# A change to a kernel

A Trainium2 kernel in raw Bass. Each change is traced through the code before it is run; then its result is given, and at the end why.

## The inputs

From the reference program:

~~~python
D_MODEL = 1024
BATCH = 1
SEQ = 256
DEPTH = 2
GRID_W = 64
CTX_LEN = 256
ROPE_THETA = 10000.0
NORM_EPS = 1e-6
NEG_INF = -1e30
BLOCK = 128
WINDOW = 128
A_HEADS = 8
A_KV_HEADS = 2
A_HEAD_DIM = 64
B_HEADS = 4
B_QK_DIM = 64
B_V_DIM = 2 * B_QK_DIM
A_Q_W = A_HEADS * A_HEAD_DIM
A_KV_W = A_KV_HEADS * A_HEAD_DIM
B_QK_W = B_HEADS * 2 * B_QK_DIM
B_V_W = B_HEADS * B_V_DIM
AB_Q_W = A_Q_W + B_QK_W
AB_IN_W = AB_Q_W + 2 * A_KV_W + B_QK_W + B_V_W
AB_OUT_W = A_Q_W + B_V_W
C_HEADS = 16
C_Q_LORA = 384
C_KV_LORA = 256
C_NOPE = 64
C_ROPE = 32
C_V = 64
C_IN_W = C_Q_LORA + C_KV_LORA + C_ROPE
C_OUT_W = C_HEADS * C_V
FFN_HIDDEN = ((8 * D_MODEL + 3 * 256 - 1) // (3 * 256)) * 256
N_EVEN = (DEPTH + 1) // 2
N_ODD = DEPTH // 2
F32 = jnp.float32
DEPTH_2 = 1
HGRN_HEADS = 4
HGRN_DK = 128
HGRN_DV = 128
HGRN_WIDTH = HGRN_HEADS * HGRN_DK
HGRN_CHUNK = 64
SGU_GROUPS = 4
SGU_CHUNK = 128
SGU_WIDTH = 512
SGU_GROUP_DIM = SGU_WIDTH // SGU_GROUPS
N_EXPERTS = 16
EXPERT_FF = 2048
def setup_inputs(seed=0):
    out = dict(first_inputs(seed))
    for name, value in second_inputs(seed + 1).items():
        if name != "x":
            out[name + "_2"] = value
    return out
def setup_inputs(seed=0):
    import zlib
    import numpy as np
    out = dict(_drawn_inputs(seed))
    spreads = {}
    factors = {'ab_sink': 8.0,
     'diff_lambda': 2.82,
     'diff_subln_g': 2.972,
     'mla_q_norm_g': 8.0,
     'mla_kv_norm_g': 3.647,
     'ctx_2': 6.524,
     'c_ctx_2': 8.0,
     'ada_b_2': 2.875,
     'norm_mix_w_2': 3.489,
     'norm_ffn_w_2': 3.742,
     'hgrn_lb_logits_2': 8.0,
     'hgrn_norm_w_2': 8.0,
     'sgu_norm_w_2': 6.056,
     'sgu_b_2': 6.521}
    for name, (base, spread) in spreads.items():
        noise = np.random.default_rng([zlib.crc32(name.encode()), seed]).standard_normal(out[name].shape)
        drawn = base * np.exp(spread * noise) if base else spread * noise
        out[name] = jnp.asarray(drawn.astype(out[name].dtype))
    for name, factor in factors.items():
        out[name] = (out[name] * factor).astype(out[name].dtype)
    return out
~~~

## The kernel

This version passes the check below. Parts that the changes do not touch are left out, as marked.

~~~python
import math
from contextlib import ExitStack
import concourse.bass as bass
import numpy as np
from concourse import mybir
ALU = mybir.AluOpType
ACT = mybir.ActivationFunctionType
F32 = mybir.dt.float32
U8 = mybir.dt.uint8
AX_X = mybir.AxisListType.X
P = 128
D = 1024
# ... lines 13 to 23 left out
FFN = ((8 * D + 3 * 256 - 1) // (3 * 256)) * 256
KF = FFN // P
CH, QL, KVL, NOPE, ROPE, CV = 16, 384, 256, 64, 32, 64
CQK = NOPE + ROPE
LAM_INIT = 0.8 - 0.6 * math.exp(0.0)
HH = 4
# ... lines 30 to 33 left out
SLOTS = 7
SPARE = 3
SLOT = 4096
# ... lines 37 to 41 left out
for _n, _w in (("ident", 128), ("ones", 128), ("eps", 1), ("perm_c", 128), ("cos_c", 256), ("sin_c", 256),
# ... lines 43 to 56 left out
def tables():
# ... lines 58 to 61 left out
    put("ident", np.eye(P, dtype=np.float32))
# ... lines 63 to 94 left out
    for s in LEVELS:
        m.append(((j // (2 * s)) == (i // (2 * s))) & ((j // s) % 2 != (i // s) % 2))
# ... lines 97 to 110 left out
        self.sem, self.planned = sem, 0
# ... lines 112 to 115 left out
def build(nc, A, tab_f, tab_m, vrows, out):
    es = ExitStack()
    with es:
        def sb(name, shape, dt=F32):
            return es.enter_context(nc.sbuf_tensor(name, shape, dt))
        def sem(name):
            return es.enter_context(nc.semaphore(name))
        ring = sb("ring", [P, SLOTS, SLOT])
        X = sb("X", [P, KD, T2])
        H = sb("H", [P, KD, T2])
# ... lines 126 to 129 left out
        MOD = sb("MOD", [P, 3, 48, 2])
# ... lines 131 to 133 left out
        SC = sb("SC", [P, KD, 2, 32])
# ... lines 135 to 139 left out
        RTR = sb("RTR", [P, 72])
        RWA = sb("RWA", [P, KD, NE])
        LBIAS = sb("LBIAS", [P, 1])
        ps = es.enter_context(nc.psum_tensor("ps", [P, BANKS, 512], F32))
# ... lines 144 to 148 left out
        ident, ones = ft("ident"), ft("ones")
        FREED = FTAB[:, FT["perm_ab"][0]:FT["perm_ab"][0] + 1024]
        def ar(off, *dims):
            n = int(np.prod(dims))
            a = AR[:, off:off + n]
            if len(dims) == 1:
                return a
            names = "abc"[:len(dims)]
            return a.rearrange(f"p ({' '.join(names)}) -> p {' '.join(names)}", **dict(zip(names, dims)))
        small_loaded = sem("small_loaded")
# ... lines 159 to 164 stand in the diff
        dve_step, act_step = sem("dve_step"), sem("act_step")
        cond_ready = sem("cond_ready")
        fg_ready = sem("fg_ready")
        sums_ready = sem("sums_ready")
        left_ready = sem("left_ready")
# ... lines 170 to 208 left out
        o_ready = Signal(sem("o_ready"))
        lat_ready = Signal(sem("lat_ready"))
        logf_ready = Signal(sem("logf_ready"))
        four_ready = Signal(sem("four_ready"))
# ... lines 213 to 221 stand in the diff
                last_in[s] = len(jobs)
            else:
                s = SLOTS + spare
                after.append(-1)
            slot_of.append(s)
            job_at[label] = len(jobs)
            jobs.append(dmas)
        SPARE_OF = {("gu", 0, 5 + i): i for i in range(SPARE)}
        SPARE_AT = [[ar(9216 + 2048 * kk, 4, 2, TX) for kk in range(2)], [ar(3072 + 2048 * kk, 4, 2, TX) for kk in range(2)],
                    [a[:, :, TX:T2].rearrange("p (t a) n -> p t a n", t=4) for a in (H, X)]]
        def rows(w, r0, r1, c0, c1):
            k, n = (r1 - r0) // P, c1 - c0
            return (lambda s: ring[:, s, 0:k * n].rearrange("p (k n) -> p k n", k=k),
                    w[r0:r1, c0:c1].rearrange("(k p) n -> p k n", p=P))
        def runs(w, r0, r1):
# ... lines 237 to 247 stand in the diff
                def dst(half):
                    return lambda s: ring[:, s, :].rearrange("p (k g n) -> p k g n", k=KD, g=2)[:, :, half, :]
# ... lines 250 to 269 stand in the diff
        def by_part(w, k, heads, h0, width, parts):
            for at, c0, c1 in parts:
                n = heads * (c1 - c0)
                yield (lambda s, at=at, n=n: ring[:, s, at + k * n:at + (k + 1) * n].rearrange("p (h c) -> p h c", h=heads),
                       w[k * P:(k + 1) * P, :].rearrange("p (h c) -> p h c", c=width)[:, h0:h0 + heads, c0:c1])
        for i in range(2):
            job(("wq_b", i), *(d for k in range(3) for d in
                               by_part(A["mla_wq_b"][0], k, 8, 8 * i, CQK, ((0, 0, NOPE), (1536, NOPE, CQK)))))
        job("wkv_b", *(d for k in range(2) for d in
                       by_part(A["mla_wkv_b"][0], k, CH, 0, NOPE + CV, ((0, 0, NOPE), (2048, NOPE, NOPE + CV)))))
        for i in range(2):
            job(("mla_out", i), rows(A["mla_w_out"][0], 0, D, i * 512, (i + 1) * 512))
        job("in2_ctx", rows(A["w_in_2"][0], 0, D, 512, 1024))
        job("in2_ctx1", rows(A["w_in_2"][0], 0, D, 1024, 1280))
        ffn_jobs(1)
        for i in range(11):
            c = [512, 1024, 0, 1536, 2048, 2560, 3072, 3584, 4096, 4608, 5120][i]
            job(("in2", i), rows(A["w_in_2"][0], 0, D, c, c + 512))
        job("branch_a", rows(A["w_branch_a_2"][0], 0, 512, 0, D))
        job("branch_b", rows(A["w_branch_b_2"][0], 0, 512, 0, D))
        for i in range(2):
            job(("out2", i), rows(A["w_out_2"][0], 0, D, i * 512, (i + 1) * 512))
        for e in range(NE):
            for i in range(8):
                w = A[("expert_w_gate_2", "expert_w_up_2")[i // 4]][0, e]
                part = w[(i % 4) * 256:(i % 4 + 1) * 256, :]
                if ("gu", e, i) in SPARE_OF:
                    n = SPARE_OF["gu", e, i]
                    job(("gu", e, i), *((lambda s, n=n, kk=kk: SPARE_AT[n][kk].rearrange("p t a n -> p (t a) n"),
                                         part.rearrange("(p k) (t n) -> p k t n", k=2, t=8)[:, kk, :, :]) for kk in range(2)),
                        spare=n)
                else:
                    job(("gu", e, i), runs(w, (i % 4) * 256, (i % 4 + 1) * 256))
            for i in range(4):
                w = A["expert_w_down_2"][0, e]
                if (e, i) == (NE - 1, 3):
                    job(("dn", e, i), *((lambda s, cc=cc: ring[:, s, cc * D:(cc + 1) * D],
                                         w[i * 512:(i + 1) * 512, :].rearrange("(p k) n -> p k n", k=4)[:, cc, :]) for cc in range(4)))
                else:
                    job(("dn", e, i), runs(w, i * 512, (i + 1) * 512))
        loads = [0] * (SLOTS + SPARE)
        loaded_at = []
        for j, dmas in enumerate(jobs):
            loads[slot_of[j]] += len(dmas)
            loaded_at.append(16 * loads[slot_of[j]])
        place, takes = {}, [0] * BANKS
        owed = [0]
        def take(pe, key, fixed=False):
            b = BANKS - 1 if fixed else sum(n for n in takes[:TURN]) % TURN
            use = takes[b]
            takes[b] += 1
            place[key] = (b, use + 1)
            if use:
                pe.wait_ge(bank_free[b], use)
            return b
        def mm(out_, lhsT, rhs, start, stop, full=None):
            m = nc.tensor.matmul(out_, lhsT=lhsT, rhs=rhs, start=start, stop=stop)
            if full is not None:
                m.then_inc(bank_full[full], 1)
            elif owed[0]:
                m.then_inc(weights_used, 1)
                owed[0] -= 1
            return m
        def weights(pe, label):
            j = job_at[label]
            pe.wait_ge(slot_loaded[slot_of[j]], loaded_at[j])
            return ring[:, slot_of[j], :]
        def gate_up(pe, e, i):
            n = SPARE_OF.get(("gu", e, i))
            if n is None:
                w = weights(pe, ("gu", e, i)).rearrange("p (k n) -> p k n", k=2)
                return lambda kk, t: w[:, kk, t * 512:(t + 1) * 512]
            pe.wait_ge(slot_loaded[SLOTS + n], loaded_at[job_at["gu", e, i]])
            return lambda kk, t: SPARE_AT[n][kk][:, t, :, :]
# ... lines 344 to 353 left out
        def pe_dense(pe, key, w, col, H_, T, K=KD, M=P, pre=None, between=None):
            b = take(pe, key)
            for k in range(K):
                if pre is not None:
                    pre.ready(pe, k)
                mm(ps[0:M, b, 0:T], w[:, k, col:col + M], H_[:, k, 0:T], k == 0, k == K - 1,
# ... lines 360 to 365 left out
            def step(self, ins):
                self.n += 1
                ins.then_inc(self.own, 1)
                self.eng.wait_ge(self.own, self.n)
            def mark(self, ins, sig, value):
                s = sig.sem if isinstance(sig, Signal) else sig
                ins.then_inc(s, 1)
                self.eng.wait_ge(s, value)
            def free(self, ins, key):
                b, use = place[key]
                ins.then_inc(bank_free[b], 1)
                self.eng.wait_ge(bank_free[b], use)
        V = nc.vector
        S = nc.scalar
# ... lines 380 to 385 left out
        def pe_vectors(pe):
            pe.wait_ge(small_loaded, SMALL)
            for i in range(3):
                b = take(pe, ("vec", i))
                nc.tensor.transpose(ps[:, b, 0:P], VROW[:, i, :], ident).then_inc(bank_full[b], 1)
        def dve_vectors(c):
            c.step(V.memset(SC[:], 0.0))
# ... lines 393 to 396 left out
        def act_cond(c):
            c.eng.wait_ge(vec_ready, 1)
            for i, n in enumerate(("c", "c_ctx", "c_2", "c_ctx_2")):
                ins = S.activation(SC[:, :, i // 2, i % 2], vec(n, 0, 8), ACT.Silu)
# ... lines 401 to 418 left out
        def dve_lam(c):
# ... lines 420 to 422 left out
            c.step(V.tensor_tensor(LB[:, 3, :], LB[:, 1, :], LB[:, 2, :], ALU.add))
            c.step(V.reciprocal(LB[:, 4, :], LB[:, 3, :]))
            c.step(V.tensor_tensor(LB[:, 0, :], LB[:, 1, :], LB[:, 4, :], ALU.mult))
            c.step(V.tensor_scalar(LB[:, 5, :], LB[:, 0, :], -1.0, 1.0, ALU.mult, ALU.add))
        ADA = ar(9728, 3, 512)
        def pe_ada_job(pe, l, n):
            g, i = n // 4, n % 4
            if i == 0:
                take(pe, ("ada", l, g), fixed=True)
            b = place[("ada", l, g)][0]
            w = weights(pe, ("ada", l, n)).rearrange("p (k n) -> p k n", k=2)
            for kk in range(2):
                k = 2 * i + kk
                for j in range(4):
# ... lines 437 to 451 stand in the diff
            dst = MOD[:, l, 16 * g:16 * g + 16, :].rearrange("p (j i) s -> p j i s", j=4)
            c.free(V.tensor_copy(dst, src), ("adaT", l, g))
        def dve_mods(c, l, lo=0, hi=6):
            n = 8 * (hi - lo)
            bias = vec(f"ada_b{l}", 8 * lo, n).unsqueeze(2).broadcast_to([P, n, 2])
            c.step(V.tensor_tensor(MOD[:, l, 8 * lo:8 * hi, :], MOD[:, l, 8 * lo:8 * hi, :], bias, ALU.add))
            for w in range(2):
                if lo <= 3 * w + 1 < hi:
                    g = vec("norm_g", (l * 4 + 2 * w) * 8, 8) if l < 2 else vec(("norm_mix", "norm_ffn")[w], 0, 8)
                    c.step(V.scalar_tensor_tensor(out=AMP[:, l, w, :, :], in0=MOD[:, l, 24 * w + 8:24 * w + 16, :],
                                                  scalar=1.0, in1=g.unsqueeze(2).broadcast_to([P, 8, 2]),
                                                  op0=ALU.add, op1=ALU.mult))
                if l < 2 and lo <= 3 * w + 2 < hi:
                    g = vec("norm_g", (l * 4 + 2 * w + 1) * 8, 8).unsqueeze(2).broadcast_to([P, 8, 2])
                    c.step(V.tensor_tensor(GATE[:, l, w, :, :], MOD[:, l, 24 * w + 16:24 * w + 24, :], g, ALU.mult))
        def pe_adaln0(pe):
            pe.wait_ge(cond_ready, 1)
            for n in range(4):
                pe_ada_job(pe, 0, n)
            pe_ada_turn(pe, 0, 0)
        def dve_adaln0(c):
            dve_ada_rows(c, 0, 0)
# ... lines 474 to 493 stand in the diff
                for t in range(tcs):
                    if k == 0:
                        ready(pe, t)
                    m = nc.tensor.transpose(ps[:, b, t * P:(t + 1) * P], at(t, k), ident)
                m.then_inc(bank_full[b], 1)
# ... lines 499 to 506 left out
        def pe_sums(pe, key, chunks, sq, T, wait):
            b = take(pe, key)
            for k in range(chunks):
                wait(pe, k)
                mm(ps[:, b, 0:T], ones, sq(k), k == 0, k == chunks - 1, b if k == chunks - 1 else None)
        def act_rstd(c, key, base, width, T, dst, sig=rstd_ready):
            b = full_of(c.eng, key)
            c.free(S.activation(dst, ps[:, b, 0:T], ACT.Ln, scale=1.0 / width, bias=ft("eps")), key)
            c.mark(S.activation(dst, dst, ACT.Exp, scale=-0.5), sig, base + 1)
        class Pre:
# ... lines 517 to 524 left out
            def act(self, c, wait):
                act_squares(c, self.sq, KD, lambda k: X[:, k, 0:self.T], self.squares, wait)
                act_rstd(c, ("sum", self.name), self.rs, D, self.T, RS[:, 0:self.T])
# ... lines 528 to 534 left out
            def pe(self, pe):
                pe_sums(pe, ("sum", self.name), KD, self.squares, self.T,
# ... lines 537 to 550 left out
        class PartPre:
            def __init__(self, name, l, w, part):
                self.name, self.l, self.w, self.part, self.t = (name, part), l, w, part, HALF[part]
                self.sq = part_squares[part].plan(KD)
                self.sum = part_sum[part].plan(1)
# ... lines 556 to 560 left out
            def act_rs(self, c):
                act_rstd(c, ("sum", self.name), self.rs, D, TX, RS[:, self.t], part_rstd[self.part])
# ... lines 563 to 567 left out
            def pe(self, pe):
                b = take(pe, ("sum", self.name))
                pe.wait_ge(part_sum[self.part].sem, self.sum + 1)
                mm(ps[:, b, 0:TX], ones, H[:, 0, self.t], True, True, b)
            def ready(self, pe, k):
                pe.wait_ge(part_h[self.part].sem, self.h + k + 1)
            def dve_fold(self, c, k):
                c.eng.wait_ge(part_squares[self.part].sem, self.sq + k + 1)
                ins = V.tensor_tensor(H[:, 0, self.t], H[:, 0, self.t], H[:, k, self.t], ALU.add)
                (c.step(ins) if k < KD - 1 else c.mark(ins, part_sum[self.part], self.sum + 1))
# ... lines 578 to 584 left out
        class PartPost:
            def __init__(self, name, l, w, part, Y, SQ, split=0):
# ... lines 587 to 589 left out
                self.sum = part_sum[part].plan(1)
# ... lines 591 to 600 left out
            def act_rs(self, c):
                act_rstd(c, ("sum", (self.name, self.part)), self.rs, D, TX, RS[:, self.t], part_rstd[self.part])
            def pe(self, pe):
                b = take(pe, ("sum", (self.name, self.part)))
                pe.wait_ge(part_sum[self.part].sem, self.sum + 1)
                mm(ps[:, b, 0:TX], ones, self.SQ(0)[:, self.t], True, True, b)
            def dve_fold(self, c, k):
                c.eng.wait_ge(part_squares[self.part].sem, self.sq + k + 1)
                ins = V.tensor_tensor(self.SQ(0)[:, self.t], self.SQ(0)[:, self.t], self.SQ(k)[:, self.t], ALU.add)
                (c.step(ins) if k < KD - 1 else c.mark(ins, part_sum[self.part], self.sum + 1))
            def dve_add(self, c, k):
                freed(c.eng, self.key(k))
                c.step(V.tensor_tensor(self.Y(k)[:, self.t], self.Y(k)[:, self.t], RS[:, self.t], ALU.mult))
                c.mark(V.tensor_tensor(X[:, k, self.t], X[:, k, self.t], self.Y(k)[:, self.t], ALU.add), part_x[self.part],
# ... lines 615 to 638 left out
        class Attention:
# ... lines 640 to 644 left out
            def pe_scores(self, pe, i):
                g = self.groups[i]
                banks = [take(pe, ("s", g.key, m)) for m in range(2)]
                for b, (q, k) in zip(banks, g.maps):
                    mm(ps[:, b, 0:g.nk], q, k, True, True, b)
            def pe_turn(self, pe, i):
                g = self.groups[i]
                for u in range(len(g.vals)):
                    b = take(pe, ("t", g.key, u))
                    pe.wait_ge(probs_ready.sem, self.prob[i] + u + 1)
                    for j in range(g.nk // P):
                        m = nc.tensor.transpose(ps[:, b, j * P:(j + 1) * P], PR[:, i % 2, u, j * P:(j + 1) * P], ident)
                    m.then_inc(bank_full[b], 1)
            def pe_values(self, pe, i):
# ... lines 659 to 663 left out
                for j in range(kc):
                    for u in range(n):
                        mm(ps[u * g.dv:(u + 1) * g.dv, b, 0:P], g.vals[u][j], self.turned(i, u)[:, j // 2, j % 2 * P:(j % 2 + 1) * P],
# ... lines 667 to 680 left out
            def dve_stats(self, c, i):
                g = self.groups[i]
                st = ST[:, i % 2, :]
                for m in range(2):
                    b = full_of(c.eng, ("s", g.key, m))
                    if g.mask is not None:
                        c.step(V.tensor_tensor(ps[:, b, 0:TX], ps[:, b, 0:TX], g.mask, ALU.add))
# ... lines 688 to 706 left out
            def act(self, c):
# ... lines 708 to 710 left out
                for i, g in enumerate(self.groups):
# ... lines 712 to 721 left out
            def dve_probs(self, c, i):
# ... lines 723 to 726 left out
                if g.sink is not None:
                    c.step(V.tensor_tensor(st[:, 6:8], st[:, 6:8], st[:, 8:10], ALU.add))
# ... lines 729 to 733 left out
                else:
                    c.step(V.tensor_tensor(st[:, 5:6], st[:, 5:6], LAM[:, 6:7], ALU.mult))
                    c.step(V.tensor_scalar(p[0], p[0], st[:, 4:5], None, ALU.mult))
                    c.mark(V.scalar_tensor_tensor(out=p[0], in0=p[1], scalar=st[:, 5:6], in1=p[0], op0=ALU.mult, op1=ALU.add),
# ... lines 738 to 756 left out
        class Pairs:
# ... lines 758 to 767 left out
            def block(self, p, m, a):
                i, j = self.at[p]
                n = job_at[("w13", self.l, i)]
                w = ring[:, slot_of[n], :].rearrange("p (k n) -> p k n", k=KD)
                return w[:, 4 * a:4 * a + 4, 256 * m + j * P:256 * m + (j + 1) * P]
            def pe(self, pe):
                T1, T2, T3, T4 = self.four
                (B11, _), (B21, B22) = ((h[:, :, self.x], h[:, :, self.y]) for h in (self.low, self.high))
                for p, (i, j) in enumerate(self.at):
# ... lines 777 to 780 left out
                    for n, A_, B_ in ((1, A11, B11), (2, A12, B21), (6, S2, T2), (7, S3, T3), (5, S1, T1), (4, A22, T4),
# ... lines 782 to 787 left out
                        for k in range(4):
                            mm(ps[:, b, 0:self.T], A_[:, k, :], B_[:, k, :], k == 0, k == 3, b if k == 3 else None)
# ... lines 790 to 809 left out
            def dve_blocks(self, c, p):
                S1, S2, S4 = self.sums[p % 2]
                A11, A12, A21, A22 = (self.block(p, m, a) for m in range(2) for a in range(2))
                n = job_at[("w13", self.l, self.at[p][0])]
                c.eng.wait_ge(slot_loaded[slot_of[n]], loaded_at[n])
                c.step(V.tensor_tensor(S1, A21, A22, ALU.add))
# ... lines 816 to 826 left out
            def dve(self, c):
# ... lines 828 to 831 left out
                for p in range(last + 1):
# ... lines 833 to 838 left out
                    c.free(V.tensor_tensor(u, v, p6, ALU.add), ("p", 6, self.l, p))
                    p2 = product(p, 2)
                    c.free(V.tensor_tensor(v, v, p2, ALU.add), ("p", 2, self.l, p))
# ... lines 842 to 844 left out
                    c.free(V.tensor_tensor(w, u, p7, ALU.add), ("p", 7, self.l, p))
                    p5 = product(p, 5)
                    c.step(V.tensor_tensor(y, w, p5, ALU.add))
                    c.free(V.tensor_tensor(u, u, p5, ALU.add), ("p", 5, self.l, p))
                    p4 = product(p, 4)
                    c.free(V.tensor_tensor(w, w, p4, ALU.add), ("p", 4, self.l, p))
                    self.dve_gated(c, p, 0, w)
                    p3 = product(p, 3)
                    c.free(V.tensor_tensor(u, u, p3, ALU.add), ("p", 3, self.l, p))
                self.dve_gated(c, last, 1, self.hid_of(last, self.y))
        HID = ar(0, KF, T2)
        TG = ar(11264, 2, 512)
        NW, SPLIT = KF // 2, 5
        def w13(pe, l, i):
            return weights(pe, ("w13", l, i)).rearrange("p (k n) -> p k n", k=KD)
        def pe_ffn0(pe):
# ... lines 861 to 872 left out
                    used()
            pairs0.pe(pe)
            pe.wait_ge(pair_hid.sem, pairs0.hid + 2 * len(pairs0.at))
            def w2(n):
                return weights(pe, ("w2", 0, n))[:, 0:KF * P].rearrange("p (k n) -> p k n", k=KF)
# ... lines 878 to 885 stand in the diff
                        used()
        def act_ffn0(c):
            def raw(n):
                if n in (0, 2, 4, 6):
                    j = n // 2
# ... lines 891 to 916 left out
        def dve_ffn0(c):
# ... lines 918 to 921 left out
                c.free(V.tensor_tensor(HID[:, j, HALF[1]], TG[:, j % 2, HALF[1]], ps[:, b, 0:TX], ALU.mult), key)
            for j in range(4):
                freed(c.eng, ("g", 0, j, 0))
                freed(c.eng, ("u", 0, j, 0))
                hid = HID[:, j, HALF[0]]
# ... lines 927 to 942 stand in the diff
                dve_norms(c, post0f[part], pre1a[part])
        HID1 = ar(0, KF, TX)
        def pe_ffn1(pe):
            for i in range(1):
                w = w13(pe, 1, i)
# ... lines 948 to 955 left out
            for n in range(KD):
                w = weights(pe, ("w2", 1, n))[:, 0:KF * P].rearrange("p (k n) -> p k n", k=KF)
                pe_dense(pe, (("ffn", 1), n, 0), w, 0, HID1, TX, K=KF)
# ... lines 959 to 982 left out
        VA = ar(7168, 4, P)
        VB = ar(7680, 4, 512)
# ... lines 985 to 989 left out
        def pe_ab_in(pe, pre):
            turn = []
            def first_two(w):
                banks = [take(pe, ("qk", cq)) for cq in range(2)]
                for part in range(2):
                    t = HALF[part]
                    for k in range(KD):
                        pre.ready_part(pe, k, part)
                        for cq, b in enumerate(banks):
                            mm(ps[:, b, t], w[:, k, cq * P:(cq + 1) * P], H[:, k, t], k == 0, k == KD - 1,
# ... lines 1000 to 1003 left out
            def rotate(cq):
                b = take(pe, ("rot", cq))
                freed(pe, ("qk", cq))
                mm(ps[:, b, 0:TX], ft("perm_ab"), QK[:, cq, 0:TX], True, True, b)
            for jb in range(5):
# ... lines 1009 to 1012 left out
                for jj, col, cq in AB_CHUNKS[2:]:
                    if jj == jb:
                        pe_dense(pe, ("qk", cq), w, col * P, H, T2)
                        turn.append(cq)
                        if len(turn) > 1:
                            rotate(turn.pop(0))
                        if cq == 4:
                            place[("qk", 5)] = place[("qk", 4)]
                            turn.append(5)
                if jb in (2, 4):
                    for t in range(4):
                        b = take(pe, ("v", jb, t))
                        width, c0 = (P, P) if jb == 2 else (512, 0)
                        for k in range(KD):
                            mm(ps[:, b, 0:width], H[:, k, t * P:(t + 1) * P], w[:, k, c0:c0 + width], k == 0,
# ... lines 1028 to 1032 left out
                if jb == 2:
                    pe_ada_turn(pe, 0, 1)
                if jb < 4:
                    for n in range(4 + 2 * jb, 6 + 2 * jb):
                        pe_ada_job(pe, 0, n)
            pe_ada_turn(pe, 0, 2)
        def act_ab_in(c):
            for jb in range(5):
# ... lines 1041 to 1044 left out
                if jb in (2, 4):
                    for t in range(4):
                        b = full_of(c.eng, ("v", jb, t))
                        dst, width = (VA[:, t, :], P) if jb == 2 else (VB[:, t, :], 512)
                        c.free(S.activation(dst, ps[:, b, 0:width], ACT.Copy), ("v", jb, t))
        def dve_rope(c, i, dst, key, tmp, cos, sin, rows=P):
            b = full_of(c.eng, key)
            n = int(np.prod(dst.shape[1:]))
            rot = ps[0:rows, b, 0:n]
            if len(dst.shape) == 3:
                rot = rot.rearrange("p (a b) -> p a b", a=dst.shape[1])
            c.free(V.tensor_tensor(tmp, rot, sin, ALU.mult), key)
            c.step(V.tensor_tensor(dst, dst, cos, ALU.mult))
            c.mark(V.tensor_tensor(dst, dst, tmp, ALU.add), roped, i + 1)
        def dve_ab_in(c):
            c.eng.wait_ge(tables_loaded, 16)
            for i, cq in enumerate(ROPED):
# ... lines 1062 to 1068 left out
                if i == 6:
                    dve_ada_rows(c, 0, 1)
                if i == 9:
                    dve_ada_turned(c, 0, 1)
            dve_ada_rows(c, 0, 2)
            dve_ada_turned(c, 0, 2)
            dve_mods(c, 0, 2, 6)
        ab_groups = []
        for h in range(BH):
            for qc in range(4):
# ... lines 1079 to 1082 left out
                ab_groups.append(Group(("b", h, qc), maps, T2 - k0, DH ** -0.5, [vals], P, H[:, 4 + h, qc * P:(qc + 1) * P]))
        for h in range(0, AH, 2):
            for qc in range(4):
# ... lines 1086 to 1091 left out
                ab_groups.append(Group(("a", h, qc), maps, T2 - k0, DH ** -0.5, [vals, vals], 64,
# ... lines 1093 to 1098 left out
        def step_of(i, after):
            h, r = divmod(i - after, 4)
# ... lines 1101 to 1128 left out
        def pe_out(pe, name, label, Hf, T, wait):
            wait(pe)
            for i in range(2):
                w = weights(pe, (label, i)).rearrange("p (k n) -> p k n", k=KD)
                for j in range(4):
                    b = take(pe, (name, 4 * i + j))
                    for k in range(KD):
                        mm(ps[:, b, 0:T], w[:, k, j * P:(j + 1) * P], Hf(k), k == 0, k == KD - 1,
# ... lines 1137 to 1140 left out
        def pe_mla_out(pe):
            for n in range(KD):
# ... lines 1143 to 1147 left out
                for k in range(KD):
                    mm(ps[:, b, 0:TX], w[:, k, n % 4 * P:(n % 4 + 1) * P], KM[:, 2 * k, 0:TX], k == 0, k == KD - 1,
# ... lines 1150 to 1372 left out
        BC = [ar(7168, HH, T2), ar(9216, HH, T2)]
        spare = FREED.rearrange("p (h t) -> p h t", h=HH)
# ... lines 1375 to 1492 left out
        def dve_hgrn_state(c):
            for d in range(2):
                for t in range(2):
                    b = full_of(c.eng, ("kwt", d, t))
                    dst = BC[d][:, :, TX + t * P:TX + (t + 1) * P]
# ... lines 1498 to 1919 left out
        def pe_aside(pe, e):
# ... lines 1921 to 1927 left out
            if e == 2:
                pe.wait_ge(pick_ready, 3)
                for h in range(2):
                    b = take(pe, ("sgt", h))
                    for a in range(2):
                        for t in range(2):
                            g = 2 * h + a
                            m = nc.tensor.transpose(ps[:, b, a * TX + t * P:a * TX + (t + 1) * P],
                                                    PICKG[:, t, g * P:(g + 1) * P], ident)
                    m.then_inc(bank_full[b], 1)
            if e in (1, 3):
                t = e // 2
                for g in range(2):
                    b = take(pe, ("xt", t, g))
                    for k in range(4):
                        m = nc.tensor.transpose(ps[:, b, k * P:(k + 1) * P], X[:, 4 * g + k, t * P:(t + 1) * P], ident)
# ... lines 1944 to 1966 left out
        def dve_first_expert(c):
            for half in range(2):
                ins = V.tensor_tensor(DIAG[:, 4 * half:4 * half + 4, :], ident.unsqueeze(1).broadcast_to([P, 4, P]),
# ... lines 1970 to 1979 left out
        def pe_combine(pe, g):
# ... lines 1981 to 1983 left out
            for t in range(2):
                for h in range(2):
                    b = take(pe, ("comb", g, t, h))
                    mm(ps[:, b, :], SGT[r, g, t * P:(t + 1) * P], YE[r, g, h * 512:(h + 1) * 512], True, True, b)
        def dve_combine(c, g):
            for t in range(2):
                for h in range(2):
                    b = full_of(c.eng, ("comb", g, t, h))
                    xt = XT[:, t, h * 512:(h + 1) * 512]
                    c.free(V.tensor_tensor(xt, xt, ps[:, b, :], ALU.add), ("comb", g, t, h))
        def pe_row(pe, b):
            assert take(pe, ("last", b), fixed=b == BANKS - 1) == b
            mm(ps[:, b, 0:TX], ident, XT[:, b // 4, b % 4 * TX:(b % 4 + 1) * TX], True, False)
# ... lines 1997 to 2006 left out
        def pe_experts(pe):
            for e in range(NE):
                for half, name in enumerate(("hg", "hu")):
# ... lines 2010 to 2013 left out
                    for i in range(4):
                        w = gate_up(pe, e, 4 * half + i)
                        for kk in range(2):
                            k = 2 * i + kk
                            for t in range(4):
                                mm(ps[32 * t:32 * t + 32, b, :], XS[e // 4][:, k, e % 4 * CAP:(e % 4 + 1) * CAP],
                                   w(kk, t), k == 0, k == 7, b if k == 7 and t == 3 else None)
# ... lines 2021 to 2027 left out
                for i in range(4):
                    m = nc.tensor.transpose(ps[:, b, i * P:(i + 1) * P], HS[:, i::4], ident)
# ... lines 2030 to 2034 left out
                for i in range(4):
                    last = (e, i) == (NE - 1, 3)
                    w = ring[:, slot_of[job_at["dn", e, i]], :] if last else weights(pe, ("dn", e, i))
                    w = w.rearrange("p (k n) -> p k n", k=4)
                    for cc in range(4):
                        if last:
                            pe.wait_ge(last_loaded[cc], 16)
                        for t in range(4):
                            mm(ps[32 * t:32 * t + 32, b, 0:TX], HT[:, cc, 32 * i:32 * i + 32],
# ... lines 2044 to 2051 left out
            for t in range(2):
                if late // 4 == t:
                    pe_row(pe, late)
                for j in range(4):
                    r = slice(32 * j, 32 * j + 32)
                    m = mm(ps[:, 4 * t + j, 0:TX], LAST_SG[r, t * P:(t + 1) * P], LAST_YE[r, :], False, True)
# ... lines 2058 to 2122 left out
        pairs0 = Pairs(0, 2, TX, H, HID, block_sums(12288),
                       [ring[:, held_slot, 1024 * a:1024 * (a + 1)].rearrange("p (k t) -> p k t", k=4) for a in range(4)],
# ... lines 2125 to 2153 left out
        def _(pe):
            pe_vectors(pe)
            pe_load(pe, "x0", lambda t, k: XIN[:, t, k * P:(k + 1) * P], 4, lambda e, t: e.wait_ge(x_loaded, 32))
            pre0a.pe(pe)
            pe_adaln0(pe)
            pe_ab_in(pe, pre0a)
            pe.wait_ge(roped.sem, rope_base + len(ROPED))
# ... lines 2161 to 2167 stand in the diff
            pe.wait_ge(o_ready.sem, sub_o + 4)
            pe_ab_out(pe)
            pe_ffn0(pe)
            pe_mla_in(pe)
            pe.wait_ge(roped.sem, qrope + 4)
# ... lines 2173 to 2190 left out
        def _(sp):
            sp.dma_start(VROW, vrows).then_inc(small_loaded, 16)
            sp.dma_start(FTAB[:, 0:FT_FIRST], tab_f[:, 0:FT_FIRST]).then_inc(small_loaded, 16)
            for i, w in enumerate(("x", "ctx")):
                sp.dma_start(XIN[:, 2 * i:2 * i + 2, :], A[w][0].rearrange("(t p) n -> p t n", p=P)
                             ).then_inc(x_loaded, 16)
            for j, dmas in enumerate(jobs):
                s = slot_of[j]
# ... lines 2199 to 2205 stand in the diff
                    sp.wait_ge(y_ready, KD)
                for n, (dst, src) in enumerate(dmas):
                    done = last_loaded[n] if j == len(jobs) - 1 else slot_loaded[s]
                    sp.dma_start(dst(s), src).then_inc(done, 16)
            for t in range(2):
                sp.wait_ge(fin_ready, t + 1)
                sp.dma_start(out[0, t * P:(t + 1) * P, :], OUT[:, t, :]).then_inc(out_written, 16)
            sp.wait_ge(out_written, 32)
# ... lines 2214 to 2263 left out
        def _(dve):
            c = Chain(dve, dve_step)
            dve.wait_ge(small_loaded, SMALL)
            dve_vectors(c)
            dve_load(c, "x0", 0, T2)
            dve_adaln0(c)
            pre0a.dve(c)
            dve_small(c)
# ... lines 2272 to 2281 stand in the diff
            attn1.dve(c)
            dve_mla_out(c)
            dve_ffn1(c)
            dve_hgrn_in(c)
# ... lines 2286 to 2315 left out
~~~

## The check

Each version is built for the chip and then run in the instruction-level simulator with its race detector on. The run must end, and the outputs must be finite and agree with the reference within bounds. A version can fail by a data race, a semaphore race, a deadlock, NaN or inf, wrong values, a read of memory that it has not written, or a refusal by the build. The simulator fills memory that was never written with NaN and refuses most reads of bytes that still belong to an earlier tile.

## Change 1, to the kernel above

~~~diff
--- before.py
+++ after.py
@@ -159,6 +159,8 @@
         slot_loaded = [sem(f"slot_loaded{i}") for i in range(SLOTS + SPARE)]
         last_loaded = [sem(f"last_loaded{i}") for i in range(4)]
         weights_used = sem("weights_used")
+        rows_used = sem("rows_used")
+        pick_c = sem("pick_c")
         bank_full = [sem(f"bank_full{i}") for i in range(BANKS)]
         bank_free = [sem(f"bank_free{i}") for i in range(BANKS)]
         out_written = sem("out_written")
@@ -213,9 +215,10 @@
         blocks_ready = Signal(sem("blocks_ready"))
         silu_ready = Signal(sem("silu_ready"))
         pair_hid = Signal(sem("pair_hid"))
-        jobs, job_at = [], {}
+        jobs, job_at, by_dve = [], {}, []
         slot_of, after, last_in = [], [], [s - SLOTS for s in range(SLOTS)]
-        def job(label, *dmas, spare=None):
+        def job(label, *dmas, spare=None, dve=False):
+            by_dve.append(dve)
             if spare is None:
                 s = min(range(SLOTS), key=lambda a: last_in[a])
                 after.append(int(last_in[s]))
@@ -237,11 +240,15 @@
             k, n = (r1 - r0) // P, w.shape[-1]
             return (lambda s: ring[:, s, 0:k * n].rearrange("p (k n) -> p k n", k=k),
                     w[r0:r1, :].rearrange("(p k) n -> p k n", p=P))
-        def ada_jobs(l, which=range(12)):
+        def ada_jobs(l, which=range(12), dve=False):
             w = A["ada_w_2"][0] if l == 2 else A["ada_w"][l]
             for i in which:
                 g, k = i // 4, 2 * (i % 4)
-                job(("ada", l, i), rows(w, k * P, (k + 2) * P, g * 2048, (g + 1) * 2048))
+                job(("ada", l, i), rows(w, k * P, (k + 2) * P, g * 2048, (g + 1) * 2048), dve=dve)
+        def pe_uses(j):
+            return j + 1 - sum(by_dve[:j + 1])
+        def dve_uses(j):
+            return sum(by_dve[:j + 1])
         def ffn_jobs(l):
             w13, w2 = A["ffn_w13"][l], A["ffn_w2"][l]
             for i in range(KF // 2):
@@ -250,20 +257,23 @@
                 job(("w13", l, i), *((dst(h), w13[:, h * FFN + i * 256:h * FFN + (i + 1) * 256]
                                       .rearrange("(k p) n -> p k n", p=P)) for h in range(2)))
             for n in range(KD):
+                if l == 0:
+                    ada_jobs(1, BESIDE_W2[n], dve=True)
                 job(("w2", l, n), rows(w2, 0, FFN, n * P, (n + 1) * P))
+        BESIDE_W2 = [range(0, 1), range(1, 2), range(2, 3), range(3, 5), range(5, 8), range(8, 10), range(10, 12), range(0)]
         AB_COLS = [(0, 512), (512, 1024), (1024, 1280), (1280, 1792), (1792, 2304)]
         ada_jobs(0, range(4))
         for i, (a, b) in enumerate(AB_COLS):
             job(("ab_in", i), rows(A["ab_w_in"][0], 0, D, a, b))
             if i < 4:
                 ada_jobs(0, range(4 + 2 * i, 6 + 2 * i))
-        ada_jobs(1)
         ada_jobs(2)
         for i in range(2):
             job(("ab_out", i), rows(A["ab_w_out"][0], 0, D, i * 512, (i + 1) * 512))
         held_slot = slot_of[job_at[("ab_out", 1)]]
-        last_in[held_slot] = len(jobs) + KF // 2 - 0.5
+        last_in[held_slot] = math.inf
         ffn_jobs(0)
+        last_in[held_slot] = job_at["w2", 0, 5]
         mw = A["mla_w_in"][0]
         job("mla_q", rows(mw, 0, D, 0, QL))
         job("mla_kv", rows(mw, 0, D, QL, QL + KVL + ROPE))
@@ -437,15 +447,52 @@
                     mm(ps[32 * j:32 * j + 32, b, :], SC[:, k, l // 2, :], w[:, kk, j * 512:(j + 1) * 512],
                        k == 0, k == 7, b if k == 7 and j == 3 else None)
             used()
+        HELD = ring[:, held_slot, :]
+        def ada_at(l, g):
+            return HELD[:, 2048 + 512 * g:2560 + 512 * g] if l == 1 else ADA[:, g, :]
         def pe_ada_turn(pe, l, g):
             b = take(pe, ("adaT", l, g))
             freed(pe, ("ada", l, g))
             for i in range(4):
-                m = nc.tensor.transpose(ps[:, b, i * P:(i + 1) * P], ADA[:, g, i * P:(i + 1) * P], ident)
+                m = nc.tensor.transpose(ps[:, b, i * P:(i + 1) * P], ada_at(l, g)[:, i * P:(i + 1) * P], ident)
             m.then_inc(bank_full[b], 1)
         def dve_ada_rows(c, l, g):
             b = full_of(c.eng, ("ada", l, g))
-            c.free(V.tensor_copy(ADA[:, g, :], ps[:, b, :]), ("ada", l, g))
+            c.free(V.tensor_copy(ada_at(l, g), ps[:, b, :]), ("ada", l, g))
+        ROWPICK = RTR[:, 0:64]
+        PARTS = [[(HELD[:, 0:2048], 0, 2048)],
+                 [(H[:, 5:8, :].rearrange("p k t -> p (k t)"), 0, 1536), (ar(14848, 512), 1536, 2048)],
+                 [(HELD[:, 0:2048], 0, 2048)]]
+        PART_C = HELD[:, 2048:4096]
+        def dve_part_rows(c, n):
+            g, i = n // 4, n % 4
+            j = job_at["ada", 1, n]
+            c.eng.wait_ge(slot_loaded[slot_of[j]], loaded_at[j])
+            w = ring[:, slot_of[j], :].rearrange("p (k n) -> p k n", k=2)
+            todo = [(dst, kk, 0, a, b) for kk in range(2) for dst, a, b in PARTS[g]]
+            if g == 0:
+                todo += [(PART_C, kk, 1, 0, 2048) for kk in range(2)]
+            for m, (dst, kk, s, a, b) in enumerate(todo):
+                k = 2 * i + kk
+                f = SC[:, k, 0, s:s + 1]
+                if k == 0:
+                    ins = V.tensor_scalar(dst, w[:, kk, a:b], f, None, ALU.mult)
+                else:
+                    ins = V.scalar_tensor_tensor(out=dst, in0=w[:, kk, a:b], scalar=f, in1=dst, op0=ALU.mult, op1=ALU.add)
+                (c.step(ins) if m < len(todo) - 1 else c.mark(ins, rows_used, n + 1))
+        def pe_part_sums(pe, g):
+            b = take(pe, ("ada", 1, g), fixed=True)
+            if g == 0:
+                pe.wait_ge(pick_c, 1)
+            pe.wait_ge(rows_used, 4 * g + 4)
+            for j in range(4):
+                dst, a = [(d, a) for d, a, e in PARTS[g] if a <= j * 512 < e][0]
+                mm(ps[32 * j:32 * j + 32, b, :], ROWPICK[:, 0:32], dst[:, j * 512 - a:j * 512 - a + 512], True, g > 0,
+                   b if g and j == 3 else None)
+            if g == 0:
+                for j in range(4):
+                    mm(ps[32 * j:32 * j + 32, b, :], ROWPICK[:, 32:64], PART_C[:, j * 512:j * 512 + 512], False, True,
+                       b if j == 3 else None)
         def dve_ada_turned(c, l, g):
             b = full_of(c.eng, ("adaT", l, g))
             src = ps[:, b, :].rearrange("p (i j s) -> p j i s", i=4, j=4)[:, :, :, 0:2]
@@ -474,20 +521,20 @@
             dve_ada_turned(c, 0, 0)
             dve_mods(c, 0, 0, 2)
         def turns(i):
-            return range(3 * i // 2, 3 * (i + 1) // 2)
+            return range(3 * i // 4, 3 * (i + 1) // 4)
         def pe_ada_beside(pe, i):
             n, G = i // 2, (i - 9) // 8
-            if i % 8 == 1 and 0 <= G < 6:
-                pe_ada_turn(pe, 1 + G // 3, G % 3)
-            if i % 2 and n < 24:
-                pe_ada_job(pe, 1 + n // 12, n % 12)
+            if i % 8 == 1 and 0 <= G < 3:
+                pe_ada_turn(pe, 2, G)
+            if i % 2 and n < 12:
+                pe_ada_job(pe, 2, n)
         def dve_ada_beside(c, i):
             G = (i - 8) // 8
-            if i % 8 == 0 and 0 <= G < 6:
-                dve_ada_rows(c, 1 + G // 3, G % 3)
+            if i % 8 == 0 and 0 <= G < 3:
+                dve_ada_rows(c, 2, G)
             G = (i - 10) // 8
-            if i % 8 == 2 and 0 <= G < 6:
-                dve_ada_turned(c, 1 + G // 3, G % 3)
+            if i % 8 == 2 and 0 <= G < 3:
+                dve_ada_turned(c, 2, G)
         def pe_load(pe, name, at, tcs, ready):
             for k in range(KD):
                 b = take(pe, (name, k))
@@ -878,8 +925,17 @@
             for n in range(SPLIT):
                 pe_dense(pe, (("ffn", 0), n), w2(n), 0, HID, T2, K=KF)
                 used()
+                if n == 3:
+                    pe_part_sums(pe, 0)
+            pe_part_sums(pe, 1)
+            pe_ada_turn(pe, 1, 0)
             for part in range(2):
                 for n in range(SPLIT, KD):
+                    if (part, n) == (0, 6):
+                        pe_part_sums(pe, 2)
+                        pe_ada_turn(pe, 1, 1)
+                    if (part, n) == (0, 7):
+                        pe_ada_turn(pe, 1, 2)
                     between = {(1, 5): (8, post0f[0]), (1, 6): (14, pre1a[0])}.get((part, n))
                     pe_dense(pe, (("ffn", 0), n, part), w2(n), 0, HID[:, :, HALF[part]], TX, K=KF, between=between)
                     if part == 1:
@@ -927,16 +983,27 @@
                 c.mark(V.tensor_tensor(hid, hid, TG[:, j % 2, HALF[0]], ALU.mult), hid_ready, j + 1)
             for j in range(2):
                 first_hid(c, j)
-            c.eng.wait_ge(weights_used, job_at[("ab_out", 1)] + 1)
+            c.eng.wait_ge(weights_used, pe_uses(job_at[("ab_out", 1)]))
             for k in range(KD):
                 pre0f[1].ready(c.eng, k)
             pairs0.dve_four(c)
             for j in range(2, 4):
                 first_hid(c, j)
             pairs0.dve(c)
+            for n in range(9):
+                dve_part_rows(c, n)
+            dve_ada_rows(c, 1, 0)
+            for n in range(9, 12):
+                dve_part_rows(c, n)
+            dve_ada_rows(c, 1, 1)
+            dve_ada_turned(c, 1, 0)
             for k in range(1, SPLIT):
                 for part in range(2):
                     post0f[part].dve_fold(c, k)
+            dve_ada_rows(c, 1, 2)
+            dve_ada_turned(c, 1, 1)
+            dve_ada_turned(c, 1, 2)
+            dve_mods(c, 1)
             for part in range(2):
                 for k in range(SPLIT, KD):
                     post0f[part].dve_fold(c, k)
@@ -2161,7 +2228,7 @@
             for t in range(4):
                 freed(pe, ("v", 4, t))
             attn0.pe(pe)
-            for i in range(48, 51):
+            for i in range(24, 27):
                 pe_ada_beside(pe, i)
             for qc in range(4):
                 freed(pe, ("o", ("a", AH - 2, qc)))
@@ -2199,7 +2266,10 @@
                 if j == 5:
                     sp.dma_start(FTAB[:, FT_FIRST:FT_W], tab_f[:, FT_FIRST:FT_W]).then_inc(tables_loaded, 16)
                 if after[j] >= 0:
-                    sp.wait_ge(weights_used, after[j] + 1)
+                    if by_dve[after[j]]:
+                        sp.wait_ge(rows_used, dve_uses(after[j]))
+                    else:
+                        sp.wait_ge(weights_used, pe_uses(after[j]))
                 if s == SLOTS:
                     freed(sp, ("ya", KD - 1))
                 if s == SLOTS + 1:
@@ -2272,10 +2342,12 @@
             dve_lam(c)
             dve_ab_in(c)
             attn0.dve(c)
-            for i in range(48, 51):
+            for i in range(24, 27):
                 dve_ada_beside(c, i)
-            for l in (1, 2):
-                dve_mods(c, l)
+            dve_mods(c, 2)
+            c.step(V.memset(ROWPICK, 0.0))
+            c.step(V.memset(ROWPICK[:, 0:1], 1.0))
+            c.mark(V.memset(ROWPICK[:, 33:34], 1.0), pick_c, 1)
             dve_ab_out(c)
             dve_ffn0(c)
             dve_mla_in(c)
~~~

### Trace

1. The hunks in order.
   - Semaphores: adds `rows_used` and `pick_c`.
   - `job`: records `by_dve`.
   - `ada_jobs`: takes `dve`; `pe_uses` and `dve_uses` split the job count.
   - `ffn_jobs(0)`: interleaves the twelve layer-1 ada jobs before the w2 jobs via `BESIDE_W2`. `held_slot` is out of rotation (`math.inf`), then gets `last_in = job_at["w2",0,5]`.
   - `ada_at`: puts the layer-1 rows at `HELD[:, 2048+512g:...]`.
   - `dve_part_rows`: accumulates weighted rows into HELD, H[5:8], ar(14848) and PART_C. `pe_part_sums` reduces them with ROWPICK into bank BANKS-1.
   - `turns` and the beside helpers: halved to layer 2.
   - `pe_ffn0`: three part sums and three turns.
   - `dve_ffn0`: twelve part rows, rows, turned, mods.
   - Tail of the attention: 24..26 replaces 48..50.
   - SP: waits on `rows_used` or `weights_used`.
   - DVE: ROWPICK memsets in RTR.

2. Counts. `FFN` = 11*256 = 2816, so KF = 22. HID occupies AR 0..11264, TG 11264..12288, and `block_sums` starts at 12288. The arena's width and the exact block sizes are in left-out lines. `ar(14848, 512)` ends at 15360, which equals 12288 + 6*512 if each of two sets holds three 512-wide sums.

3. Is ROWPICK right? Columns 0:32 carry a one in column 0, so each quadrant's row 0 gets the partition sum of `dst`. Columns 32:64 carry a one in column 33, so row 1 gets PART_C's sum. `start` is True once per quadrant j, and PART_C is added with start False. The Trainium skill (PSUM) puts the cleared region at bank × written quadrants, so j = 1 does not clear j = 0. For g > 0 row 1 is zero, which touches only context gates and FFN modulation of the last layer. PE waits `pick_c` at 1 before its first read. The memsets are chained by `c.step`.

4. Are the scalars right? `SC[:, k, 0, s:s+1]` is a [P,1] fp32 operand. `act_cond` wrote `SC[:, :, i//2, i%2]`, so s = 0 is c and s = 1 is c_ctx, matching layers 0 and 1. DVE has already waited on bank_full of ("ada",0,0), which PE issues after `cond_ready`, so the read is ordered.

5. Job slots. During `ffn_jobs(0)` six slots rotate. Number the tail from the first ada job: a0=0, w0=1, a1=2, w1=3, a2=4, w2=5, a3=6, a4=7, w3=8, a5=9, a6=10, a7=11, w4=12, a8=13, a9=14, w5=15, a10=16, a11=17, w6=18, w7=19. Each job waits on the one six before it:
   - w3 → a1 (rows_used ≥ 2);
   - a7 → w2_2 (weights_used);
   - w4 → a3 (rows_used ≥ 4);
   - a8 → a4 (rows_used ≥ 5);
   - a9 → w2_3;
   - w6 → w2_4;
   - w7 → a8 (rows_used ≥ 9).

6. Does this cycle? PE needs w3, whose own gate is rows 2. `pe_part_sums(pe, 0)` needs rows 4, from loads whose gates are w2_2 or earlier. `pe_part_sums(pe, 1)` needs rows 8 and the fixed bank freed by `dve_ada_rows(c, 1, 0)`, which follows n = 8. The a8 load needs rows 5 and, through SP order, w2_2 used. a9 waits on w2_3's count, delivered by the owed mechanism on a later matmul at the latest (the body of `used` is left out), and part_sums(0) supplies such a matmul. part_sums(2) needs rows 12 from a10 and a11, gated by a6 and a7. No cycle appears.

7. HELD before its first new write: pairs0 keeps T1..T4 there. DVE's `pairs0.dve(c)` waits for the last products, PE matmuls complete in program order, and those waits cover PE's reads. The same covers the final block sums at 14848 and H as the pair operand. So n = 0 and n = 4 are ordered against the pair matmuls.

8. H[5:8] against the post squares: the `SQ` argument of `post0f` is in a left-out line. If it is H, squares 5..7 come from outputs computed after part_sums(1) on PE, and a wait on those outputs' banks would cover the earlier reads. Nothing is concluded from it.

9. PART_C against the layer-1 rows. `ada_at(1,0)` is HELD 2048..2560, inside PART_C. `dve_ada_rows(c, 1, 0)` first takes `full_of(("ada",1,0))`, which fires on the last PART_C matmul, j == 3. That closes it. `ada_at(1,2)` ends at 3584, clear of HELD 0..2048.

10. HELD 0..2048 is used twice: `PARTS[0]` and `PARTS[2]` both name it. PE reads the first contents in `pe_part_sums(pe, 0)`, placed after n == 3, as four matmuls on `dst[:, j*512...]`. DVE rewrites it at n = 8 (g = 2, i = 0, k = 0): `V.tensor_scalar(dst, w[:, kk, a:b], f, None, ALU.mult)`. What holds n = 8 back until those matmuls have read?

11. DVE's program runs `for n in range(9): dve_part_rows(c, n)` and only afterwards `dve_ada_rows(c, 1, 0)`, the first DVE wait on ("ada",1,0)'s bank_full. So n = 8 comes before that wait. Inside n = 0..8 the only outside wait is `slot_loaded`; `c.step` and `c.mark` wait on DVE's own increments.

12. Could `slot_loaded` for a8 carry the order through SP? From step 5, SP has by then waited weights_used only up to w2_2, and rows_used up to 5. w2_2's release comes on PE at or just after n = 2, ahead of w2_3's dense and hence ahead of part_sums(0). w2_3's release is demanded first by a9, which SP issues after a8. So no path runs from part_sums(0) to the n = 8 write. The same holds for n = 5..7, but those write H and ar(14848), not HELD.

13. Would timing hide it? PE must wait for w2_3's load and run 22 fp32 matmuls of 512 columns before part_sums(0), while a8 can load and DVE can reach n = 8 as soon as w2_2 is used. Either order is possible. If DVE wins, columns 0..2047 of group 0 hold group 2's partial row, giving wrong shift and scale. With a race detector the unordered pair is reported whichever comes first.

14. The other group reuses: HELD[0:2048] for n = 9..11 follows the bank wait, so only n = 8 is exposed. The held slot's next load waits on w2_5's use in part 1, after `pe_ada_turn(pe, 1, 2)` at (0, 7), so it is ordered. `rows_used` has DVE as its only incrementer and `pick_c` has one increment, so neither semaphore is ambiguous.

15. Weighing. Slot accounting, PSUM flags and operands look consistent, and no deadlock is visible. The fault is the DVE overwrite of `HELD[:, 0:2048]` at n = 8 against PE's read in `pe_part_sums(pe, 0)`, one `dve_ada_rows` wait too early. The expected result is a data-race report on the ring's held slot; wrong values would come only behind it.

Verdict before the run: it fails with a data race (chance of passing: 10 in 100).

### Result

The version failed with a data race.

~~~text
RaceCondition: Single-core race (core 0)
WRITE(ring) without proper synchronization with prior op READ(ring) which is PE instruction #1666, but this WRITE is only synchronized with PE instructions through #1644.
Prior Instruction I-2344 :  PE Matmult wait:S[rows_used]>=4 out=[dt.float32@ps_set+3584:[[4096, 32], [1, 512]]] in=[dt.float32@ring_set+8192:[[28672, 128], [1, 512]], dt.float32@RTR_set:[[72, 128], [1, 32]]] start_tensor_calc=True stop_tensor_calc=False tile_size=(128, 32) tile_position=(0, 0)  update:S[weights_used]++1
Current Instruction I-13102 : DVE TensorScalarPtr wait:S[slot_loaded3]>=176 out=[dt.float32@ring_set+8192:[[28672, 128], [1, 2048]]] in=[dt.float32@ring_set+12288:[[28672, 128], [1, 2048]], dt.float32@SC_set:[[512, 128], [1, 1]]] op0=AluOpType.mult reverse0=False op1=AluOpType.bypass reverse1=False apply_transpose=False is_tensor_scalar_addr=False is_scalar_tensor_tensor=False is_tensor_tensor_scan=False negate_second_output=False  update:S[dve_step]++1
~~~

## Trying a fix

Steps 10 to 13 found this. The READ is the first matmul of `pe_part_sums(pe, 0)` on the held slot, waiting for `rows_used` 4; the DVE WRITE at `ring_set+8192` is the n = 8 `V.tensor_scalar`, ordered behind PE only through #1644, short of #1666. A repair can put n = 8 behind group 0's `bank_full`.

~~~diff
--- before.py
+++ after.py
@@ -991,8 +991,8 @@
                 first_hid(c, j)
             pairs0.dve(c)
-            for n in range(9):
+            for n in range(8):
                 dve_part_rows(c, n)
             dve_ada_rows(c, 1, 0)
-            for n in range(9, 12):
+            for n in range(8, 12):
                 dve_part_rows(c, n)
             dve_ada_rows(c, 1, 1)
~~~

`dve_ada_rows(c, 1, 0)` waits for the last group 0 matmul, so every PE read of `HELD[:, 0:2048]` precedes the n = 8 write. The new wait closes no cycle: `pe_part_sums(pe, 0)` needs `rows_used` 4 and the fourth w2 job, whose load needs only two DVE uses. No count or space changes. What remains is a fault hidden behind this one, perhaps where `post0f` keeps Y and its squares, in left-out lines. Chance of passing: 80 in 100.

The patched version passed the check.

The pass confirms the new order and shows no second fault; the patched version was not run on a chip. The patch cures the fault and gives up only the overlap of n = 8 with the wait for group 0's sums. Two phrases need limits: "every PE read of `HELD[:, 0:2048]`" holds for group 0's reads, and "needs only two DVE uses" omits that, through SP's order, the load also follows the release of w2 job 0.

## Why change 1 failed

A region that another engine reads may be rewritten for a later group only behind a wait that covers the earlier group's last reader. The `full_of` wait in `dve_ada_rows` is such a wait: by the Trainium skill's TensorE page, matmuls complete in program order. Before the change, the layer-1 rows went to `ADA[:, g, :]`, one place per group, and no partial rows were kept in the held slot.

On a chip, engines run independently and unsynchronized access to the same memory is a real hazard (Trainium skill, architecture page). The early overwrite could give wrong layer-1 modulation (not run).

The trace in hindsight. The trace's forecast was right; steps 10 to 12 decided it. One clause of step 12 is false: it puts the release of w2 job 2 ahead of w2 job 3's dense. The two PE numbers differ by 22, the number of matmuls in that dense, so they likely place the release on its first matmul. The wait for w2 job 3's load, which step 13 counts as delay for PE, is then already over at that release. The release still precedes `pe_part_sums(pe, 0)`, so the conclusion stands. The slot numbering recounts correctly: a8 is 13 and waits on a4, a9 is 14 and waits on w2 job 3. Step 6's owed increment is confirmed, since the reported matmul carries an increment of `weights_used`. The patched version's pass settles, for the simulator, the doubts about deadlock, PSUM flags and H[5:8]. Steps 2 and 8 rested on left-out lines (`block_sums`, the `SQ` argument), and step 3's remark on which context values matter was a guess.

To carry over. When a scratch region is reused for a later group, find the writer's first wait that covers the earlier group's last reader, directly or through another engine, and check that it precedes the first overwriting trip. A load semaphore covers another engine's reads only up to the releases that the loader awaited before it issued the load.
